# A change to a kernel

A Trainium2 kernel in raw Bass. Each change is traced through the code before it is run; then its result is given, and at the end why.

## The inputs

From the reference program:

~~~python
D_MODEL = 1024
BATCH = 1
SEQ = 512
DEPTH = 2
HEAD_DIM = 64
ROPE_DIM = HEAD_DIM // 4
ROPE_THETA = 500000.0
NORM_EPS = 1e-6
Q_BLOCK = 128
D_FF = 4 * D_MODEL
A_HEADS = 8
A_NOPE = HEAD_DIM - ROPE_DIM
A_KV_RANK = 256
IDX_HEADS = 8
IDX_DIM = 64
TOPK_MAX = 256
B_HEADS = 8
C_HEADS = 16
C_KV_GROUPS = 2
C_HPG = C_HEADS // C_KV_GROUPS
CMP_LEN = 32
CMP_STRIDE = 16
CMP_HIDDEN = 2 * HEAD_DIM
SEL_LEN = 64
SEL_N_MAX = 16
WINDOW = 512
N_BRANCH = 3
FORCE_SCORE = 1e4
AB_WIDTHS = (A_HEADS * HEAD_DIM, A_KV_RANK, ROPE_DIM, IDX_HEADS * IDX_DIM, IDX_DIM, IDX_HEADS,
             B_HEADS * HEAD_DIM, B_HEADS * HEAD_DIM, B_HEADS * HEAD_DIM, B_HEADS)
AB_IN = sum(AB_WIDTHS)
C_WIDTHS = (C_HEADS * HEAD_DIM,) + (C_KV_GROUPS * HEAD_DIM,) * 6 + (C_HEADS * N_BRANCH,)
C_IN = sum(C_WIDTHS)
MIX_WIDTH_AB = (A_HEADS + B_HEADS) * HEAD_DIM
MIX_WIDTH_C = C_HEADS * HEAD_DIM
N_EVEN = (DEPTH + 1) // 2
N_ODD = DEPTH // 2
DEPTH_2 = 1
CHUNK = 64
DA_HEADS = 4
DA_HEAD_DIM = 64
def setup_inputs(seed=0):
    out = dict(first_inputs(seed))
    for name, value in second_inputs(seed + 1).items():
        if name != "x":
            out[name + "_2"] = value
    return out
def setup_inputs(seed=0):
    import zlib
    import numpy as np
    out = dict(_drawn_inputs(seed))
    spreads = {}
    factors = {'a_kv_norm': 5.487,
     'a_kidx_norm': 2.954,
     'c_pe_k': 25.96,
     'c_pe_v': 5.017,
     'qn_g_2': 8.0,
     'kn_g_2': 5.425,
     'lam_q1_2': 5.761,
     'lam_k1_2': 5.164,
     'lam_q2_2': 10.753,
     'lam_k2_2': 2.804,
     'subln_g_2': 15.058,
     'sb_out_g_2': 13.511,
     'b_router_g_2': 21.704,
     'b_router_e_2': 23.264,
     'g_ffn_2': 5.74}
    for name, (base, spread) in spreads.items():
        noise = np.random.default_rng([zlib.crc32(name.encode()), seed]).standard_normal(out[name].shape)
        drawn = base * np.exp(spread * noise) if base else spread * noise
        out[name] = __import__('jax').numpy.asarray(drawn.astype(out[name].dtype))
    for name, factor in factors.items():
        out[name] = (out[name] * factor).astype(out[name].dtype)
    return out
~~~

## The kernel

This version passes the check below. Parts that the changes do not touch are left out, as marked.

~~~python
from contextlib import ExitStack
import numpy as np
import concourse.bass as bass
from concourse import mybir
from concourse.alu_op_type import AluOpType as ALU
F32 = mybir.dt.float32
I32 = mybir.dt.int32
U32 = mybir.dt.uint32
ACT = mybir.ActivationFunctionType
AX = mybir.AxisListType
P = 128
T = 512
# ... lines 13 to 15 left out
NB = T // P
D_FF = 4096
FT = D_FF // P
# ... lines 19 to 21 left out
RING = 6
HD = 64
# ... lines 24 to 27 left out
NE, NG, EPG = 32, 4, 8
# ... lines 29 to 31 left out
PIECES = 6
SLOTS = 15
LAST = 3
LATE = 7
BUCKETS = 32
LV = 640
# ... lines 38 to 46 left out
CH_2 = CH_M1 + 2 * FT
CH_2O = CH_2 + N_2
N_CH = CH_2O + N_O
MLP = [("up", 0), ("up", 1), ("down", 0), ("up", 2), ("down", 1), ("up", 3), ("down", 2), ("down", 3)]
SCALED = {"ab": 0, "m0": N_AB, "c": N_AB + FT, "m1": N_AB + FT + N_C, "2": N_AB + 2 * FT + N_C, "end": N_AB + 2 * FT + N_C + N_2}
PAIRS = {"ab": 0, "abo": 4, "m0": 8, "h0": 12, "c": 28, "co": 32, "m1": 36, "h1": 40, "2": 56, "2o": 60}
def shape_constants():
# ... lines 54 to 94 left out
    rel = np.arange(LV) - (T - 1)
# ... lines 96 to 110 left out
        self.at, w = {}, 0
# ... lines 112 to 128 left out
def lay_out(i):
# ... lines 130 to 133 left out
    aq, ckv, akr, aqi, aki, awi, bq, bk, bv, bf = np.cumsum([0, 512, 256, 16, 512, 64, 8, 512, 512, 512])
# ... lines 135 to 171 left out
    row = lambda v: np.broadcast_to(v.reshape(1, -1), (P, v.size))
# ... lines 173 to 188 left out
class Signals(dict):
    def __init__(self, nc, stack):
        self.nc, self.stack = nc, stack
    def new(self, *names):
        for n in names:
            self[n] = self.stack.enter_context(self.nc.semaphore(n))
class Chain:
    def __init__(self, sem):
        self.sem, self.n = sem, 0
    def link(self, ins):
        ins.then_inc(self.sem, 1)
        self.n += 1
        return self.n
class Channel:
    def __init__(self, bank, filled, emptied):
        self.bank, self.filled, self.emptied = bank, filled, emptied
        self.n, self.at = 0, {}
    def end(self, ins, name):
        ins.then_inc(self.filled, 1)
        self.n += 1
        self.at[name] = self.n
class Core:
    def __init__(self, nc, t, cpack, vpack, out, stack):
        self.nc, self.t, self.cpack, self.vpack, self.out, self.stack = nc, t, cpack, vpack, out, stack
        self.pe, self.act, self.dve, self.pool, self.sp = nc.tensor, nc.scalar, nc.vector, nc.gpsimd, nc.sync
# ... lines 214 to 223 left out
    def const(self, name):
        return self.cpack.view(self.consts, name)
    def vec(self, name):
        return self.vpack.view(self.vecs, name)
def signals(k):
    s = k.s
    s.new("x_in0", "x_in1", "x_in2", "x_in3", "vecs_in", "consts_in", "tables_in", *(f"ring_in{j}" for j in range(RING)))
    s.new("gains_in", "eps_ready", "u_ready", "h_ready", "prod_done", "first_out", "shared", "combined", "ws_ready", "us_ready", "scaled")
    s.new("sum_square_g", "sums_ready_g", "fin_log", "fin_sum")
    s.new("act_chain", "dve_chain", "square_ready", "square_used", "root_ready", "sum_square", "sums_ready")
    s.new("filled6", "emptied6", "filled7", "emptied7", "roped")
    s.new("wu_in", "ck_ready", "ki_normed", "gate_abs", "gate_log", "cum_ready", "cum_in")
    s.new("idx_done", "idx_read", "idx_added")
    s.new("lg_done", "masked", "exp_done", "t_done", "turned0", "turned1")
# ... lines 238 to 244 stand in the diff
    nc, sb = k.nc, k.sb
    k.x = sb("x", [P, KT, T])
# ... lines 247 to 256 left out
    k.bank = [k.stack.enter_context(nc.psum_tensor(f"bank{b}", [P, T], F32)).ap() for b in range(8)]
# ... lines 258 to 263 stand in the diff
    k.m1 = [sb(f"first{q}", [P, HT], stack=k.dense) for q in range(2)]
    k.u3 = [sb(f"third{q}", [P, HT], stack=k.dense) for q in range(2)]
    k.us = {}
    with ExitStack() as st:
        soft_buffers(k, st)
        k.y = sb("y_ab", [P, N_AB + 1, T], stack=st)
        k.us["ab"] = quarters(k.eb, 3)
# ... lines 271 to 274 left out
        k.vd = sb("v_dsa", [P, NB, T], stack=st)
# ... lines 276 to 281 stand in the diff
    with ExitStack() as st:
# ... lines 283 to 309 left out
    with ExitStack() as st:
        soft_buffers(k, st)
        k.y2 = sb("y_2", [P, N_2, T], stack=st)
        k.nt = [sb(f"norm_root{b}", [P, T], stack=st) for b in range(2)]
        k.sg = sb("subln_s", [P, 1], stack=st)
        k.gq = sb("gq_s", [P, 1], stack=st)
# ... lines 316 to 322 stand in the diff
    k.yscr = nc.dram_tensor("y_pairs", [4 * T, D // 2], F32, kind="Internal").ap()
    k.scr = nc.dram_tensor("bias_scratch", [4, P * LV], F32, kind="Internal").ap()
def quarters(ap, n):
    return [ap[:, 2 * i:2 * i + 2, :].rearrange("p a (h t) -> p (a h) t", t=HT) for i in range(n)]
def exp_buffers(k, st):
    k.eb = k.sb("exps", [P, 6, T], stack=st)
    k.E = [k.eb[:, b, :] for b in range(6)]
# ... lines 330 to 340 left out
        k.act_own, k.dve_own = Chain(k.s["act_chain"]), Chain(k.s["dve_chain"])
# ... lines 342 to 348 left out
AQ, AQI, BQ, BK, CKV, MI, MF, BV = 0, 4, 8, 12, 16, 18, 19, 20
KC, KS, KW, VC, VS, VW, GL = 8, 9, 10, 11, 12, 13, 14
DQ, DK, DV, SQ, SK, SV = 0, 4, 8, 12, 16, 20
# ... lines 352 to 382 left out
    pe, s, ch = k.pe, k.s, k.ch7
# ... lines 384 to 395 left out
    pe, s, ch = k.pe, k.s, k.ch7
# ... lines 397 to 401 left out
    pe, s, ch = k.pe, k.s, k.ch6
# ... lines 403 to 408 left out
    at = {1: 0, 6: 2, 7: 4, 5: 6, 2: 1, 4: 3, 3: 5} if n in OPENING else {1: 0, 6: 1, 7: 2, 5: 3, 2: 4, 4: 5, 3: 6}
# ... lines 410 to 413 left out
def pe_block(k, c, tile, sums, at=None, order=(0, 1, 2, 3), mid=None):
# ... lines 415 to 423 left out
        for ch in k.channels:
            pe.wait_ge(ch.emptied, ch.n)
    pe.wait_ge(s[f"ring_in{c % RING}"], 16 * (c // RING + 1))
    pe.wait_ge(s[f"ring_in{(c + 1) % RING}"], 16 * ((c + 1) // RING + 1))
# ... lines 428 to 441 left out
        for bank, w, x in four:
# ... lines 443 to 461 left out
def pe_out(k, first, name, order=(0, 1, 2, 3)):
# ... lines 463 to 480 left out
def pe_turn(k, ch, name, tiles):
    pe = k.pe
    pe.wait_ge(ch.emptied, ch.n)
    for m, src in enumerate(tiles):
        ins = pe.transpose(ch.bank[:, m * P:(m + 1) * P], src, k.const("ident"))
    ch.end(ins, name)
def pe_ab_prepare(k):
# ... lines 488 to 490 left out
    pe.wait_ge(s["scaled"], SCALED["m0"])
# ... lines 492 to 505 left out
    pe, y, ch = k.pe, k.y, k.ch7
# ... lines 507 to 511 left out
    pe, y, ch = k.pe, k.y, k.ch7
# ... lines 513 to 536 left out
def pe_soft(k):
    pe, s = k.pe, k.s
    pe.wait_ge(s["idx_read"], 24)
    pe.wait_ge(s["cum_in"], 16 * 16)
    for step in range(len(SOFT) + 4):
# ... lines 542 to 547 stand in the diff
            pe_k_dsa(k, m + 1)
        if m < 4 and at == 2:
            pe_v_dsa(k, m)
        if 0 <= step - 2 < len(SOFT):
# ... lines 552 to 559 stand in the diff
    if n >= 2:
        pe.wait_ge(s["masked"], 2 * (n - 1))
# ... lines 562 to 577 left out
def gate_rows(m, a, n, first=0):
    at = HD * a + 32 * (m % 2) + first
# ... lines 580 to 592 left out
    pe, s, ch = k.pe, k.s, k.ch6
# ... lines 594 to 603 left out
    pe, s, ch = k.pe, k.s, k.ch7
# ... lines 605 to 610 left out
def pe_c_prepare(k):
    pe, s, y = k.pe, k.s, k.yc
    pe.wait_ge(s["scaled"], SCALED["m1"])
# ... lines 614 to 619 left out
        ch = k.channels[x]
# ... lines 621 to 641 left out
        m, at = divmod(step, 8)
# ... lines 643 to 677 left out
    pe, s, ch = k.pe, k.s, k.ch6
# ... lines 679 to 691 left out
    pe, ch = k.pe, k.ch7
# ... lines 693 to 698 left out
    pe, s, ch = k.pe, k.s, k.ch7
# ... lines 700 to 712 left out
def pe_norm_tiles(k, name, kinds):
    pe, s = k.pe, k.s
    for i, kind in enumerate(kinds):
        n, ch = len(k.square_free), k.channels[i % 2]
        pe.wait_ge(s["square_ready"], n + 1)
        pe.wait_ge(ch.emptied, ch.n)
        ch.end(pe.matmul(ch.bank, k.const(kind), k.sqp[n % 2], start=True, stop=True), (name, i))
        k.square_free.append((ch.filled, ch.n))
# ... lines 721 to 737 stand in the diff
        if step < len(DA):
            pe_da_logits(k, step)
# ... lines 740 to 745 left out
def pe_da_logits(k, n):
# ... lines 747 to 750 left out
    for a in range(2):
        r = slice(a * HD, (a + 1) * HD)
        pe.matmul(logits_bank(k, n, a)[:, 0:P * (b + 1)], k.y2[r, DQ + h, b * P:(b + 1) * P], k.y2[r, DK + h, 0:P * (b + 1)],
                  start=True, stop=True).then_inc(s["d_lg_done"], 1)
def pe_da_turn(k, n):
# ... lines 756 to 761 stand in the diff
    for j in range(b + 1):
        ins = pe.transpose(k.bank[4 + n % 2][:, j * P:(j + 1) * P], e[:, j * P:(j + 1) * P], k.const("ident"))
    ins.then_inc(s["d_t_done"], 1)
def pe_da_values(k, n):
    pe, s, ch = k.pe, k.s, k.ch6
# ... lines 767 to 774 left out
    pe, ch = k.pe, k.ch7
# ... lines 776 to 806 left out
        for a, ch in enumerate(k.channels):
# ... lines 808 to 856 left out
def act_square_sum(k, nth, i, t):
    act, s = k.act, k.s
    act.wait_ge(s["sums_ready"], 7 * nth + (max(1, i - 2) if i >= 2 else 0))
    act.activation(k.sqp[i % 2], k.x[:, t, :], ACT.Square).then_inc(s["sum_square"], 1)
# ... lines 861 to 864 left out
def act_square(k, src):
# ... lines 866 to 868 left out
    act.activation(k.sqp[n % 2], src, ACT.Square).then_inc(k.s["square_ready"], 1)
    k.squares += 1
def act_root(k, name, ch, src, dst, n):
    act = k.act
    act.wait_ge(ch.filled, ch.at[name])
    act.activation(dst, src, ACT.Ln, bias=k.eps[0:dst.shape[0]], scale=1.0 / n).then_inc(ch.emptied, 1)
    act.wait_ge(ch.emptied, ch.at[name])
    act.activation(dst, dst, ACT.Exp, scale=-0.5).then_inc(k.s["root_ready"], 1)
    k.roots += 1
    k.root_at[name] = k.roots
def act_take(k, ch, name, dst, src):
    k.act.wait_ge(ch.filled, ch.at[name])
    k.act.copy(dst, src).then_inc(ch.emptied, 1)
def act_project(k, first, n, y, root):
    for j in range(0, n, 2):
# ... lines 884 to 889 stand in the diff
    act.wait_ge(ch.filled, ch.at["norm_fin"])
    act.activation(log, ch.bank, ACT.Ln, bias=k.eps, scale=1.0 / D).then_inc(ch.emptied, 1)
    act.wait_ge(ch.emptied, ch.at["norm_fin"])
    act.activation(mean, log, ACT.Exp, scale=-1.0).then_inc(s["fin_log"], 1)
    act.wait_ge(k.ch6.emptied, k.ch6.at["norm_a2"])
# ... lines 895 to 906 left out
        for t, at in ((2 * i + 1, 1), (2 * i, 2)):
# ... lines 908 to 914 left out
def act_square_g(k, i, t):
# ... lines 916 to 918 left out
    act.activation(k.sqg[i % 2], k.x[:, t, :], ACT.Square, scale=k.vec("g_fin")[:, t:t + 1]).then_inc(s["sum_square_g"], 1)
def act_mlp(k, first, layer, root):
    act, s = k.act, k.s
    for i, (kind, q) in enumerate(MLP[:-1]):
        for j in range(0, KT, 2):
# ... lines 924 to 929 left out
            if kind == "up":
                for a in (1, 0):
                    act.wait_ge(s["scaled"], SCALED[f"m{layer}"] + KT * q + j + 2 - a)
                    act.activation(k.hs[q % 2][:, j + a, :], k.rc[a], ACT.Square).then_inc(s["h_ready"], 1)
def act_ab_prepare(k):
    act, s, y = k.act, k.s, k.y
    act.wait_ge(s["scaled"], SCALED["m0"])
# ... lines 937 to 965 left out
    at = P * (10 * a + b * (b + 1) // 2)
# ... lines 967 to 977 left out
def act_soft(k):
# ... lines 979 to 984 stand in the diff
            act_take(k, k.ch7, ("v_dsa", m), k.vd[:, m, :], k.ch7.bank)
# ... lines 986 to 988 left out
        if 0 <= n < len(SOFT):
            w = P * (SOFT[n][2] + 1)
            if n:
# ... lines 992 to 997 stand in the diff
            act_take(k, k.ch7, ("store", kind, m), k.u[:, m + (4 if kind == "fox" else 0), :], k.ch7.bank)
def act_c_prepare(k):
    act, s, y = k.act, k.s, k.yc
    wins = y[:, VC, :].rearrange("p (n l) -> p l n", l=CMP_STRIDE)
    act.wait_ge(s["scaled"], SCALED["m1"])
# ... lines 1003 to 1012 left out
    for x, ch in ((0, k.ch7), (1, k.ch6)):
# ... lines 1014 to 1019 left out
        m, at = divmod(step, 8)
# ... lines 1021 to 1033 left out
def nsa_weights_free(k, eng, n):
    m, x, b = NSA[n]
    if b == 0 and m and x == 0:
        eng.wait_ge(k.s["c_weighed"], m)
    if b == 0 and m and x == 1:
        eng.wait_ge(k.ch6.filled, k.ch6.at["nsa", m - 1])
def act_nsa_turned(k, n):
# ... lines 1041 to 1043 left out
    for a in range(2):
        act.wait_ge(s["c_t_done"], 2 * n + a + 1)
        act.copy(k.ceT[x][a][:, 0:b + 1, b * P:(b + 1) * P],
# ... lines 1047 to 1062 stand in the diff
        act.wait_ge(k.ch7.emptied, k.ch7.at["sb_store", 3])
    for i in range(len(tiles) + 1):
        if i < len(tiles):
            act_square(k, tiles[i])
        if i:
            if i >= 3:
                act.wait_ge(s[used], i - 2)
            act_root(k, (name, i - 1), k.channels[(i - 1) % 2], k.channels[(i - 1) % 2].bank, k.nt[(i - 1) % 2], sizes[i - 1])
def act_da(k):
    act, s = k.act, k.s
    for step in range(len(DA) + 4):
# ... lines 1074 to 1076 left out
        if 0 <= n < len(DA) and n % 2 == 0:
            w = P * (DA[n][1] + 1)
            if n >= 2:
                act.wait_ge(k.ch6.filled, k.ch6.at["da", n - 2])
# ... lines 1081 to 1108 left out
def vector_program(k):
# ... lines 1110 to 1113 left out
    dve.tensor_tensor(k.gfa, k.vec("g_fin"), k.vec("g_a2"), ALU.mult).then_inc(s["eps_ready"], 1)
# ... lines 1115 to 1121 left out
    dve.wait_ge(s["vecs_in"], 16)
    dve.wait_ge(s["tables_in"], 16)
# ... lines 1124 to 1141 left out
def dve_weights(k, c):
# ... lines 1143 to 1150 left out
    dve.wait_ge(s[f"ring_in{c % RING}"], 16 * (c // RING + 1))
    dve.wait_ge(s[f"ring_in{(c + 1) % RING}"], 16 * ((c + 1) // RING + 1))
# ... lines 1153 to 1191 left out
def dve_outputs(k, c, first, second, mid=None):
    dve, s, own, n = k.dve, k.s, k.dve_own, c // 2
# ... lines 1194 to 1203 left out
def dve_last_output(k, c, first):
    dve, s, n = k.dve, k.s, c // 2
    dve.wait_ge(k.dve_own.sem, k.first_at)
    dve.wait_ge(s["prod_done"], 7 * n + 7)
    dve.tensor_tensor(first[:, HT:T], first[:, HT:T], block_parts(k, n)[3], ALU.add).then_inc(s["combined"], 1)
def dve_take(k, ch, name, dst, src):
    k.dve.wait_ge(ch.filled, ch.at[name])
    k.dve.tensor_copy(dst, src).then_inc(ch.emptied, 1)
def dve_project(k, first, n, y, name):
    dve, s = k.dve, k.s
    for j in range(0, n, 2):
        c = first + j
        dve_weights(k, c + 2)
        dve_outputs(k, c, y[:, j, :], y[:, j + 1, :], (lambda: dve_fin_mean(k)) if name == "norm_a2" and j == 0 else None)
        dve.wait_ge(s["root_ready"], k.root_at[name])
        dve.wait_ge(s["combined"], 2 * (c // 2) + 1)
        dve.tensor_tensor(y[:, j + 1, :], y[:, j + 1, :], k.rs, ALU.mult).then_inc(s["scaled"], 1)
        dve_last_output(k, c, y[:, j, :])
        dve.wait_ge(s["combined"], 2 * (c // 2) + 2)
# ... lines 1223 to 1228 stand in the diff
    dve.wait_ge(s["fin_log"], 1)
    dve.wait_ge(ch.filled, ch.at["norm_a2"])
# ... lines 1231 to 1237 left out
def dve_add(k, c, j):
    dve, s, own, n = k.dve, k.s, k.dve_own, c // 2
    part, u2, u3 = block_parts(k, n), k.m1[n % 2], k.u3[n % 2]
    first, second = k.x[:, j, :], k.x[:, j + 1, :]
    top, bottom = slice(0, HT), slice(HT, T)
    dve.wait_ge(s["first_out"], n + 1)
    dve.wait_ge(own.sem, own.link(dve.tensor_tensor(first[:, top], first[:, top], u2, ALU.add)))
# ... lines 1245 to 1259 left out
    dve.tensor_tensor(first[:, bottom], first[:, bottom], part[3], ALU.add).then_inc(s["combined"], 1)
# ... lines 1261 to 1276 left out
def dve_mlp(k, first, layer, name):
    dve, s = k.dve, k.s
    behind = None
    for i, (kind, q) in enumerate(MLP[:-1]):
        for j in range(0, KT, 2):
# ... lines 1282 to 1288 left out
            if kind == "up":
# ... lines 1290 to 1293 left out
                dve.scalar_tensor_tensor(k.rc[1], k.rc[1], 0.0, k.rs, ALU.max, ALU.mult).then_inc(s["scaled"], 1)
                dve_last_output(k, c, k.rc[0])
                dve.wait_ge(s["combined"], 2 * (c // 2) + 2)
                dve.scalar_tensor_tensor(k.rc[0], k.rc[0], 0.0, k.rs, ALU.max, ALU.mult).then_inc(s["scaled"], 1)
# ... lines 1298 to 1300 left out
def dve_rope(k, ch, name, src):
    dve, own = k.dve, k.dve_own
# ... lines 1303 to 1305 left out
    dve.wait_ge(ch.filled, ch.at["rope", name])
# ... lines 1307 to 1310 left out
def dve_ab_prepare(k):
    dve, s, y, own = k.dve, k.s, k.y, k.dve_own
    z, a, c = k.gz
    dve.wait_ge(s["scaled"], SCALED["m0"])
    dve.wait_ge(own.sem, own.link(dve.tensor_scalar(z, y[0:8, MF, :], k.vec("b_f")[0:8], None, ALU.add)))
    dve.scalar_tensor_tensor(a, z, -1.0, z, ALU.mult, ALU.min).then_inc(s["gate_abs"], 1)
    dve.wait_ge(k.ch6.filled, k.ch6.at["w_idx"])
# ... lines 1318 to 1325 left out
    dve.scalar_tensor_tensor(mi[0:HD], mi[0:HD], k.vec("g_ki")[0:HD], k.sums[0:HD], ALU.mult, ALU.mult).then_inc(s["ki_normed"], 1)
# ... lines 1327 to 1333 left out
    dve.wait_ge(own.sem, own.link(dve.tensor_tensor_scan(c, k.const("ones")[0:8, 0:1].to_broadcast([8, T]), a, 0.0, ALU.mult, ALU.add)))
# ... lines 1335 to 1371 left out
    dve, own = k.dve, k.dve_own
# ... lines 1373 to 1377 left out
        at[b] = own.link(dve.match_replace(scores, top, scores, TAKEN))
    else:
        at[b] = own.link(dve.max(top, scores))
def dve_soft(k):
    dve, s, own = k.dve, k.s, k.dve_own
# ... lines 1383 to 1396 left out
        m, at = divmod(step, 4)
# ... lines 1398 to 1407 left out
        for j, at in ((2, 22), (3, 23), (0, 29), (1, len(SOFT) + 3)):
# ... lines 1409 to 1424 left out
def dve_soft_out(k, n):
    dve, s, own = k.dve, k.s, k.dve_own
    if 0 <= n < len(SOFT):
# ... lines 1428 to 1436 left out
        dve.tensor_tensor(by_head(k.on[m % 2][:, b, :]), by_head(k.ch6.bank[:, 0:P]),
                          inv.unsqueeze(2).to_broadcast([P, 2, HD]), ALU.mult).then_inc(k.ch6.emptied, 1)
def dve_c_prepare(k):
    dve, s, y, own = k.dve, k.s, k.yc, k.dve_own
    dve.wait_ge(s["scaled"], SCALED["m1"])
    g = k.gt
    dve.wait_ge(k.ch6.filled, k.ch6.at["gates"])
    dve.tensor_tensor(g, k.ch6.bank.rearrange("p (b f) -> p b f", f=P)[:, :, 0:48],
                      k.vec("b_gate").unsqueeze(1).to_broadcast([P, NB, 48]), ALU.add).then_inc(k.ch6.emptied, 1)
# ... lines 1446 to 1482 left out
    dve.wait_ge(k.ch6.filled, k.ch6.at["k_cmp"])
    dve.tensor_copy(k.kc[0:HD, 0, :], k.ch6.bank[0:HD, 0:32])
    dve.tensor_copy(k.kc[HD:P, 1, :], k.ch6.bank[HD:P, 0:32]).then_inc(k.ch6.emptied, 1)
    dve.wait_ge(k.ch7.filled, k.ch7.at["v_cmp"])
# ... lines 1487 to 1492 left out
        m, at = divmod(step, 8)
# ... lines 1494 to 1511 left out
    dve, s, own = k.dve, k.s, k.dve_own
# ... lines 1513 to 1522 left out
def dve_cmp_logits(k, m):
    dve, s, own, pc = k.dve, k.s, k.dve_own, k.pc
    mx, sm = cmp_columns(k, m)
    dve.wait_ge(k.ch7.filled, k.ch7.at["cmp", m])
# ... lines 1527 to 1530 left out
    dve.tensor_tensor(pc, pc, mx.unsqueeze(2).to_broadcast([P, 8, 32]), ALU.subtract).then_inc(s["cmp_shifted"], 1)
def dve_cmp_weights(k, m):
    dve, s, own, pc = k.dve, k.s, k.dve_own, k.pc
# ... lines 1534 to 1542 left out
    dve.tensor_tensor(pc, pc, sm.unsqueeze(2).to_broadcast([P, 8, 32]), ALU.mult).then_inc(s["cmp_weights"], 1)
def dve_2_prepare(k):
    dve, s, y, own = k.dve, k.s, k.y2, k.dve_own
    dve.wait_ge(s["scaled"], SCALED["end"])
    lam, lt = k.small[:, 400:404], k.ET[0][:, 0:P]
    lv = k.vec("lam").rearrange("p (s x) -> p s x", s=2)
    dve.wait_ge(own.sem, own.link(dve.tensor_tensor(lt, lv[:, 0, :], lv[:, 1, :], ALU.mult)))
# ... lines 1550 to 1570 stand in the diff
def dve_da(k):
    dve, s = k.dve, k.s
    dve.wait_ge(k.dve_own.sem, k.lam_at)
    for step in range(len(DA) + 4):
# ... lines 1575 to 1581 left out
        if 0 <= n < len(DA) and n % 2:
            w = P * (DA[n][1] + 1)
            if n >= 2:
                dve.wait_ge(k.ch6.filled, k.ch6.at["da", n - 2])
# ... lines 1586 to 1588 left out
        if 0 <= n < len(DA):
            h, b = DA[n]
            if b == 0 and h >= 2:
                dve.wait_ge(k.ch7.filled, k.ch7.at["da_store", h - 2])
            dve_take(k, k.ch6, ("da", n), k.on[h % 2][:, b, :], k.ch6.bank[:, 0:P])
def dve_da_mix(k, n):
    dve, s, own = k.dve, k.s, k.dve_own
# ... lines 1596 to 1605 left out
    dve, s, own = k.dve, k.s, k.dve_own
# ... lines 1607 to 1622 left out
        for a, ch in enumerate(k.channels):
# ... lines 1624 to 1628 left out
    sp = sp_tile(k, a, j)[:, 0:w]
# ... lines 1630 to 1638 left out
def sync_program(k):
    sp, s, t = k.sp, k.s, k.t
    gains = slice(0, k.vpack.at["b_gate"][0])
    sp.dma_start(k.vecs[:, gains], t["vecs"][:, gains]).then_inc(s["gains_in"], 16)
    for c in range(N_CH):
# ... lines 1644 to 1649 left out
        if c == 4:
            first = slice(0, k.cpack.at["rope_c"][0])
            sp.dma_start(k.consts[:, first], t["consts"][:, first]).then_inc(s["consts_in"], 16)
        sp.dma_start(k.ring[c % RING], weights_of(k, c)).then_inc(s[f"ring_in{c % RING}"], 16)
        if c == RING - 1:
            others = slice(k.vpack.at["b_gate"][0], k.vpack.width)
            sp.dma_start(k.vecs[:, others], t["vecs"][:, others]).then_inc(s["vecs_in"], 16)
            rest = slice(k.cpack.at["rope_c"][0], k.cpack.width)
            sp.dma_start(k.consts[:, rest], t["consts"][:, rest]).then_inc(s["tables_in"], 16)
            sp.dma_start(k.wuv, t["w_uv"]).then_inc(s["wu_in"], 16)
        if c == CH_ABO + RING - 1:
# ... lines 1661 to 1664 left out
            sp.wait_ge(s["cum_ready"], 1)
            for h in range(8):
# ... lines 1667 to 1672 stand in the diff
            for n in "vk":
# ... lines 1674 to 1685 stand in the diff
def moe_buffers(k):
    s = k.s
    k.dense.close()
    s.new("router_in", *(f"w_in{j}" for j in range(SLOTS) if j >= len(W_IN) and not 0 <= j - SLOTS + LATE < RING))
    s.new("routed", "route_shifted", "route_exp")
    s.new("h_turned", "h_copied0", "h_copied1", "h_stored", "x_turned", "x_copied0", "x_copied1")
    s.new("counted_in", "counted", "count_ready")
# ... lines 1693 to 1717 left out
    k.xtok = k.u.rearrange("p k t -> p (k t)").rearrange("p (b d) -> p b d", b=NB)
    k.htok = [k.xtok[:, b, :] for b in range(NB)]
    k.rtok = k.small[:, 480:496]
def moe(k):
# ... lines 1722 to 1731 left out
    for eng in (k.pe, k.act, k.dve, k.pool, k.sp):
        eng.wait_ge(s["count_ready"], 1)
# ... lines 1734 to 1739 left out
                nc.multi_engine_barrier(list(nc.engines), sems_to_clear=k.f_sems)
    nc.end_ifs()
# ... lines 1742 to 1748 stand in the diff
def piece_in(k, j):
    late = j - SLOTS + LATE
    if 0 <= late < RING:
        return k.s[f"ring_in{late}"], 16 * ((N_CH - late + RING - 1) // RING)
    return (k.s[W_IN[j]], 16) if j < len(W_IN) else (k.s[f"w_in{j}"], 0)
def load_piece(k, e, i):
    g = TURN[e, i]
    landed, before = piece_in(k, g % SLOTS)
    k.sp.dma_start(k.w[g % SLOTS], k.t["experts"][e, i]).then_inc(landed, 16)
def wait_piece(k, e, i):
    g = TURN[e, i]
    landed, before = piece_in(k, g % SLOTS)
    k.pe.wait_ge(landed, before + 16 * (g // SLOTS + 1))
def moe_sync(k):
# ... lines 1763 to 1769 stand in the diff
            sp.wait_ge(s["combined"], N_CH)
        if g == SLOTS - 2:
            for b in range(NB):
                sp.wait_ge(s["h_copied0"], b + 1)
                sp.wait_ge(s["h_copied1"], b + 1)
# ... lines 1775 to 1788 stand in the diff
    pe, s = k.pe, k.s
# ... lines 1790 to 1800 left out
    before = k.hN[:, 0:n_b + NE]
# ... lines 1802 to 1817 left out
    pe, s, ch = k.pe, k.s, k.ch7
# ... lines 1819 to 1843 left out
def pe_meta(k, e):
# ... lines 1845 to 1850 left out
    if e >= NE - LAST:
        if e > NE - LAST:
            pe.wait_ge(s["last_ready"], e - NE + LAST)
# ... lines 1854 to 1875 left out
def pe_expert(k, e):
# ... lines 1877 to 1879 left out
    if e < NE:
# ... lines 1881 to 1883 left out
        for i in range(4):
# ... lines 1885 to 1887 left out
            ins.then_inc(s["w_used"], 1)
# ... lines 1889 to 1904 left out
    if e:
# ... lines 1906 to 1908 left out
        for i in range(2):
# ... lines 1910 to 1912 left out
            ins.then_inc(s["w_used"], 1)
LAST_BANKS = ((1, 3), (6, 7))
def pe_last(k, e):
    pe, s, q = k.pe, k.s, e - NE + LAST
    pe.wait_ge(s["o_done"], e + 1)
    pe.wait_ge(s["last_ready"], LAST)
    pe.wait_ge(s["idx_ready"], NE)
    for b in range(NB):
        for a in range(2):
            i = 2 * (NB * q + b) + a
            r = slice(a * CAP, (a + 1) * CAP)
            if i >= 4:
                pe.wait_ge(s["last_done"], i - 3)
            ins = pe.matmul(k.bank[LAST_BANKS[b % 2][a]], k.ST[q][r, b * P:(b + 1) * P], k.oN[e % SETS][r, :], start=True, stop=True)
            ins.then_inc(s["last_out"], 1)
def moe_scalar(k):
# ... lines 1929 to 1946 left out
    for e in range(NE + 1):
        if e == 0:
            act_gathered(k, 0)
        if e < NE:
            act.wait_ge(s["w_used"], up_used(e))
# ... lines 1952 to 1967 left out
def act_tokens(k, blocks):
    act, s = k.act, k.s
    for b in blocks:
        for h in range(2):
# ... lines 1972 to 1984 stand in the diff
def dve_slots(k, e):
# ... lines 1986 to 1988 left out
    if e > NE - LAST:
        dve.wait_ge(s["last_turned"], e - NE + LAST)
# ... lines 1991 to 1994 left out
def dve_indices(k, e):
    dve, s, own, j = k.dve, k.s, k.dve_own, e % (2 * SETS)
# ... lines 1997 to 2003 left out
    if e >= NE - LAST:
        dve.wait_ge(s["last_turned"], e - NE + LAST + 1)
        dve.tensor_copy(k.ST[e - NE + LAST], k.bank[6]).then_inc(s["last_ready"], 1)
def moe_vector(k):
# ... lines 2008 to 2014 left out
    for e in range(NE):
        dve.wait_ge(s["w_used"], up_used(e))
# ... lines 2017 to 2031 left out
        if e == NE - 2:
            dve.wait_ge(s["x_copied0"], NB)
# ... lines 2034 to 2047 stand in the diff
    dve.wait_ge(s["paired"], 2 * NB)
def dve_last(k, e):
    dve, s, q = k.dve, k.s, e - NE + LAST
    for b in range(NB):
        for a in range(2):
            i = 2 * (NB * q + b) + a
# ... lines 2054 to 2059 stand in the diff
    dve, own = k.dve, k.dve_own
    bc = lambda v: v.unsqueeze(2).to_broadcast([P, NB, n])
    dve.wait_ge(own.sem, own.link(dve.tensor_tensor(tmp, values, bc(best), ALU.is_equal)))
    dve.wait_ge(own.sem, own.link(dve.tensor_tensor(tmp, tmp, k.const("rev8")[:, 0:n].unsqueeze(1).to_broadcast([P, NB, n]), ALU.mult)))
    dve.wait_ge(own.sem, own.link(dve.tensor_reduce(mr, tmp, AX.X, ALU.max)))
    dve.wait_ge(own.sem, own.link(dve.tensor_tensor(onehot, tmp, bc(mr), ALU.is_equal)))
def dve_route(k):
    dve, s, own = k.dve, k.s, k.dve_own
# ... lines 2068 to 2071 left out
    tmp8, pr, oh1, oh2, p2 = k.eight
# ... lines 2073 to 2078 left out
    before = k.hN[:, 0:(NB + 1) * NE].rearrange("p (b e) -> p b e", e=NE)
# ... lines 2080 to 2085 left out
    for b in range(NB):
        scaled = own.link(dve.scalar_tensor_tensor(k.lg[:, b, :], k.bank[b][:, 0:n], k.rtok[:, 4 * b:4 * b + 1], k.vec("b_router"),
                                                   ALU.mult, ALU.add))
    dve.wait_ge(own.sem, scaled)
# ... lines 2090 to 2093 left out
    dve.wait_ge(own.sem, own.link(dve.tensor_reduce(pr, big.rearrange("p b g e -> p b e g"), AX.X, ALU.add)))
    dve.wait_ge(own.sem, own.link(dve.tensor_reduce(m1, pr, AX.X, ALU.max)))
    dve.tensor_tensor(pr, pr, bc(m1, EPG), ALU.subtract).then_inc(s["route_shifted"], 1)
# ... lines 2097 to 2101 left out
    dve.wait_ge(own.sem, own.link(dve.tensor_reduce(sm, pr, AX.X, ALU.add)))
    dve.wait_ge(own.sem, own.link(dve.reciprocal(sm, sm)))
    dve.wait_ge(own.sem, own.link(dve.tensor_tensor(pr, pr, bc(sm, EPG), ALU.mult)))
    dve.wait_ge(own.sem, own.link(dve.tensor_reduce(m1, pr, AX.X, ALU.max)))
    dve_first_of_equals(k, oh1, pr, m1, tmp8, mr, EPG)
    own.link(dve.tensor_tensor(a1, big, e8(oh1), ALU.mult))
    dve.wait_ge(own.sem, own.link(dve.scalar_tensor_tensor(p2, oh1, -2.0, pr, ALU.mult, ALU.add)))
# ... lines 2109 to 2132 left out
    dve, own, n_b = k.dve, k.dve_own, NB * NE
# ... lines 2134 to 2136 left out
def moe_pool(k):
    pool, s = k.pool, k.s
    pool.wait_ge(s["zeroed"], 64)
# ... lines 2140 to 2158 left out
def fallback(k, e, c):
    pe, act, dve, sp, s = k.pe, k.act, k.dve, k.sp, k.s
    own, done, half = Chain(s["f_dve"]), Chain(s["f_pe"]), EH // 2
# ... lines 2162 to 2181 left out
    pe.wait_ge(s["f_w"], 16 * (PIECES + NB))
# ... lines 2183 to 2212 left out
    act.activation(o, k.bank[5], ACT.Copy, scale=mt[:, 2:3]).then_inc(s["f_act"], 1)
    pe.wait_ge(s["f_act"], 6)
    put = [turned, turned]
    for b in range(NB):
        for a in range(2):
# ... lines 2218 to 2221 left out
            xt = k.xtok[:, b, a * T:(a + 1) * T]
            put[a] = own.link(dve.tensor_tensor(xt, xt, k.bank[a], ALU.add))
    dve.wait_ge(own.sem, own.n)
def moe_out(k):
# ... lines 2226 to 2232 stand in the diff
    import concourse.bacc as bacc
    from concourse.bass_utils import run_bass_kernel_spmd
# ... lines 2235 to 2244 left out
~~~

## The check

Each version is built for the chip and then run in the instruction-level simulator with its race detector on. The run must end, and the outputs must be finite and agree with the reference within bounds. A version can fail by a data race, a semaphore race, a deadlock, NaN or inf, wrong values, a read of memory that it has not written, or a refusal by the build. The simulator fills memory that was never written with NaN and refuses most reads of bytes that still belong to an earlier tile.

## Change 1, to the kernel above

~~~diff
--- before.py
+++ after.py
@@ -238,7 +238,7 @@
     s.new("c_lg_done", "c_masked", "c_exp_done", "c_scaled", "c_t_done", "c_turned0", "c_turned1", "c_weighed")
     s.new("gates_exp", "cmp_k_in", "cmp_v_in", "cmp_2_in", "win_zero")
     s.new("win_v", "win_k", "hid_z", "hid_exp", "hid_ready", "cmp_shifted", "cmp_exp", "cmp_weights")
-    s.new("zeroed", "row_out", "bias_in", "lam_dot", "lam_exp", "qk_normed")
+    s.new("zeroed", "row_out", "bias_in", "lam_dot", "lam_exp", "qk_normed", "qk_square", "filled4", "emptied4", "filled5", "emptied5")
     s.new("d_lg_done", "d_masked", "d_exp_done", "d_mixed", "d_t_done", "d_turned0", "d_turned1")
     s.new("z_done", "z_read", "z_abs", "z_log", "sp_ready", "later_done", "z_less", "a_ready", "o_normed")
 def buffers(k):
@@ -258,6 +258,7 @@
     k.ch6 = Channel(k.bank[6], k.s["filled6"], k.s["emptied6"])
     k.ch7 = Channel(k.bank[7], k.s["filled7"], k.s["emptied7"])
     k.channels = [k.ch6, k.ch7]
+    k.turns = [Channel(k.bank[b], k.s[f"filled{b}"], k.s[f"emptied{b}"]) for b in (4, 5)]
     k.dense = k.stack.enter_context(ExitStack())
     k.ring = [sb(f"ring{j}", [P, KT, P], stack=k.dense) for j in range(RING)]
     k.ws = [[sb(f"w_sum{q}{i}", [P, KT // 2, P], stack=k.dense) for i in range(3)] for q in range(2)]
@@ -276,6 +277,7 @@
         k.kd = sb("k_dsa", [P, NB, T], stack=st)
         k.add = k.y[:, BV + 2:BV + 5, :]
         k.wsc = sb("w_idx", [P, NB, 8], stack=st)
+        k.row = [k.y[:, AQI:AQI + 4, :].rearrange("p b t -> p (b t)")[:, LV * (h % 3):LV * (h % 3 + 1)] for h in range(4)]
         k.gz = [ap.rearrange("p k m -> p (k m)")[0:8] for ap in k.ws[1]]
         k.frs = [k.rs, k.sums]
         k.fls = k.y[:, BV:BV + 2, :]
@@ -316,7 +318,7 @@
         k.vda = sb("v_da", [P, NB, T], stack=st)
         k.vsb = sb("v_sb", [P, NB, T], stack=st)
         k.bf = sb("bias", [P, 4, T], stack=st)
-        k.row = [k.eb.rearrange("p b t -> p (b t)")[:, LV * h:LV * (h + 1)] for h in range(4)]
+        k.qsq = [v[:, m, :] for v in (k.vda, k.vsb) for m in range(4)]
         k.us["2"] = quarters(k.eb, 3)
         k.us["2o"] = (quarters(k.vsb, 2) + quarters(k.bf, 2))[0:3]
     k.hscr = nc.dram_tensor("h_tokens", [2 * T, D // 2], F32, kind="Internal").ap()
@@ -542,6 +544,8 @@
         if step < len(SOFT):
             pe_soft_logits(k, step)
         m, at = divmod(step, 4)
+        if 1 <= m <= 4 and at == 0:
+            pe_row(k, m - 1, 1)
         if m < 4 and at == 1:
             pe_rope(k, k.ch7, ("aq", m), k.y[:, AQ + m, :])
         if m in (1, 2) and at == 0:
@@ -552,8 +556,18 @@
             pe_soft_turn(k, step - 2)
         if 0 <= step - 3 < len(SOFT):
             pe_soft_values(k, step - 3)
+        if m < 4 and at == 3:
+            pe_row(k, m, 0)
         if 0 <= step - 4 < len(SOFT) and SOFT[step - 4][2] == NB - 1:
             pe_store(k, step - 4)
+def pe_row(k, h, q):
+    pe, s, ch = k.pe, k.s, k.ch7
+    w = T if q == 0 else LV - T
+    pe.wait_ge(s["tables_in"], 16)
+    pe.wait_ge(s["vecs_in"], 16)
+    pe.wait_ge(ch.emptied, ch.n)
+    ch.end(pe.matmul(ch.bank[:, 0:w], k.vec("rel")[0:BUCKETS, h * P:(h + 1) * P],
+                     k.const("buckets")[0:BUCKETS, q * T:q * T + w], start=True, stop=True), ("row", h, q))
 def pe_soft_logits(k, n):
     pe, s = k.pe, k.s
     kind, m, b = SOFT[n]
@@ -721,17 +735,15 @@
 def pe_2_prepare(k):
     pe, s, y = k.pe, k.s, k.y2
     pe.wait_ge(s["scaled"], SCALED["end"])
-    pe.wait_ge(s["tables_in"], 16)
-    for h in range(4):
-        for q, ch in enumerate(k.channels):
-            w = T if q == 0 else LV - T
-            pe.wait_ge(ch.emptied, ch.n)
-            ch.end(pe.matmul(ch.bank[:, 0:w], k.vec("rel")[0:BUCKETS, h * P:(h + 1) * P],
-                             k.const("buckets")[0:BUCKETS, q * T:q * T + w], start=True, stop=True), ("row", h, q))
-    for i, (name, first) in enumerate((("v_da", DV), ("v_sb", SV))):
-        for b in range(NB):
-            pe_turn(k, k.channels[b % 2], (name, b), [y[:, first + m, b * P:(b + 1) * P] for m in range(4)])
-    pe_norm_tiles(k, "qk", ["pair_ones"] * 8)
+    for i in range(8):
+        ch = k.channels[i % 2]
+        pe.wait_ge(s["qk_square"], i + 1)
+        pe.wait_ge(ch.emptied, ch.n)
+        ch.end(pe.matmul(ch.bank, k.const("pair_ones"), k.qsq[i], start=True, stop=True), ("qk", i))
+        if i >= 4:
+            pe_turn(k, k.turns[i % 2], ("v_da", i - 4), [y[:, DV + m, (i - 4) * P:(i - 3) * P] for m in range(4)])
+    for b in range(NB):
+        pe_turn(k, k.turns[b % 2], ("v_sb", b), [y[:, SV + m, b * P:(b + 1) * P] for m in range(4)])
     pe.wait_ge(s["qk_normed"], 8)
 def pe_da(k):
     for step in range(len(DA) + 4):
@@ -756,6 +768,8 @@
     pe, s = k.pe, k.s
     h, b = DA[n]
     pe.wait_ge(s["d_mixed"], n + 1)
+    if n < 2:
+        pe.wait_ge(k.turns[n].emptied, k.turns[n].n)
     if n >= 2:
         pe.wait_ge(s[f"d_turned{n % 2}"], n // 2)
     e = k.E[(2 * n) % 6]
@@ -884,6 +898,10 @@
         act_first(k, first + j, y[:, j, 0:HT])
         if j == 0:
             root()
+        if first == CH_2 and 2 <= j <= 8:
+            k.act.wait_ge(k.s["scaled"], SCALED["2"] + j)
+            for t in (j - 2, j - 1):
+                k.act.activation(k.qsq[t], y[:, t, :], ACT.Square).then_inc(k.s["qk_square"], 1)
 def act_fin_roots(k):
     act, s, ch = k.act, k.s, k.ch7
     log, mean = k.rt
@@ -979,6 +997,8 @@
     act, s = k.act, k.s
     for step in range(len(SOFT) + 4):
         m, at = divmod(step, 4)
+        if 1 <= m <= 4 and at == 0:
+            act_take(k, k.ch7, ("row", m - 1, 1), k.row[m - 1][:, T:LV], k.ch7.bank[:, 0:LV - T])
         if m in (1, 2) and at == 1:
             act_take(k, k.ch7, ("k_dsa", m + 1), k.kd[:, m + 1, :], k.ch7.bank)
         if m < 4 and at == 3:
@@ -992,6 +1012,10 @@
                 act.wait_ge(k.ch6.filled, k.ch6.at["soft", n - 1])
             act.wait_ge(s["t_done"], 2 * n + 1)
             act.copy(k.ET[0][:, 0:w], k.bank[4][:, 0:w]).then_inc(s["turned0"], 1)
+        if m < 4 and at == 3:
+            if m == 3:
+                act.wait_ge(s["row_out"], 16)
+            act_take(k, k.ch7, ("row", m, 0), k.row[m][:, 0:T], k.ch7.bank)
         n = step - 4
         if 0 <= n < len(SOFT) and SOFT[n][2] == NB - 1:
             kind, m, b = SOFT[n]
@@ -1047,16 +1071,15 @@
                  k.bank[4 + a][:, 0:P * (b + 1)].rearrange("p (j t) -> p j t", t=P)).then_inc(s[f"c_turned{a}"], 1)
 def act_2_prepare(k):
     act, s, y = k.act, k.s, k.y2
-    for h in range(4):
-        act_take(k, k.ch6, ("row", h, 0), k.row[h][:, 0:T], k.ch6.bank)
-        act_take(k, k.ch7, ("row", h, 1), k.row[h][:, T:LV], k.ch7.bank[:, 0:LV - T])
     act.wait_ge(s["scaled"], SCALED["end"])
     act.wait_ge(s["lam_dot"], 1)
     act.activation(k.small[:, 400:402], k.small[:, 400:402], ACT.Exp).then_inc(s["lam_exp"], 1)
-    for name, v in (("v_da", k.vda), ("v_sb", k.vsb)):
-        for b in (0, 2):
-            act_take(k, k.ch6, (name, b), v[:, b, :], k.ch6.bank)
-    act_norm_tiles(k, "qk", [y[:, DQ + m, :] for m in range(8)], [HD] * 8, "qk_normed")
+    for i in range(8):
+        if i >= 2:
+            act.wait_ge(s["qk_normed"], i - 1)
+        act_root(k, ("qk", i), k.channels[i % 2], k.channels[i % 2].bank, k.nt[i % 2], HD)
+    for b in range(NB):
+        act_take(k, k.turns[b % 2], ("v_sb", b), k.vsb[:, b, :], k.turns[b % 2].bank)
 def act_norm_tiles(k, name, tiles, sizes, used):
     act, s = k.act, k.s
     if name == "o2":
@@ -1223,6 +1246,9 @@
         dve.tensor_tensor(y[:, j, :], y[:, j, :], k.rs, ALU.mult).then_inc(s["scaled"], 1)
         if name == "norm_a2" and j == 6:
             dve_fin(k)
+        if name == "norm_a2" and j == 10:
+            dve.wait_ge(s["bias_in"], 64)
+            k.bias_at = k.dve_own.link(dve.tensor_tensor(k.bf, k.bf, k.const("chunked").unsqueeze(1).to_broadcast([P, 4, T]), ALU.add))
 def dve_fin_mean(k):
     dve, s, ch = k.dve, k.s, k.ch6
     log, mean = k.rt
@@ -1550,21 +1576,19 @@
     dve.tensor_reduce(lam[:, 0:2], lt.rearrange("p (s x) -> p s x", s=2), AX.X, ALU.add).then_inc(s["lam_dot"], 1)
     own.link(dve.tensor_scalar(k.sg, k.vec("subln"), 1.0 - LAMBDA_INIT, None, ALU.mult))
     gains = own.link(dve.tensor_scalar(k.gq, k.vec("g_qn"), SCALE, None, ALU.mult))
-    for name, v in (("v_da", k.vda), ("v_sb", k.vsb)):
-        for b in (1, 3):
-            dve_take(k, k.ch7, (name, b), v[:, b, :], k.ch7.bank)
     dve.wait_ge(s["lam_exp"], 1)
     dve.wait_ge(own.sem, own.link(dve.tensor_tensor(lam[:, 2:3], lam[:, 0:1], lam[:, 1:2], ALU.subtract)))
     k.lam_at = own.link(dve.tensor_scalar(lam[:, 3:4], lam[:, 2:3], LAMBDA_INIT, None, ALU.add))
     dve.wait_ge(own.sem, gains)
     dve_norm_tiles(k, "qk", [y[:, DQ + m, :] for m in range(8)], [k.gq] * 4 + [k.vec("g_kn")] * 4, "qk_normed")
-    dve.wait_ge(s["bias_in"], 64)
-    dve.wait_ge(own.sem, own.link(dve.tensor_tensor(k.bf, k.bf, k.const("chunked").unsqueeze(1).to_broadcast([P, 4, T]), ALU.add)))
+    dve.wait_ge(own.sem, k.bias_at)
 def dve_norm_tiles(k, name, tiles, gains, done):
     dve, s = k.dve, k.s
     for i, src in enumerate(tiles):
         dve.wait_ge(s["root_ready"], k.root_at[name, i])
         dve.scalar_tensor_tensor(src, src, gains[i][:, 0:1], k.nt[i % 2], ALU.mult, ALU.mult).then_inc(s[done], 1)
+        if name == "qk" and i >= 4:
+            dve_take(k, k.turns[i % 2], ("v_da", i - 4), k.vda[:, i - 4, :], k.turns[i % 2].bank)
         if name == "o2" and i % 2:
             dve.wait_ge(s[done], i + 1)
             dve_input_sums(k, lambda t: k.u[:, t, :], k.us["2o"], i // 2)
@@ -1667,6 +1691,12 @@
                 m, a = divmod(h, 2)
                 sp.dma_start(k.frs[m // 2][gate_rows(m, a, 1)], k.gz[1][h:h + 1]).then_inc(s["cum_in"], 16)
                 sp.dma_start(k.fls[gate_rows(m, a, 1, 1), m // 2, :], k.gz[0][h:h + 1]).then_inc(s["cum_in"], 16)
+            for h in range(4):
+                sp.wait_ge(k.ch7.emptied, k.ch7.at["row", h, 1])
+                sp.dma_start(k.scr[h].rearrange("(p c) -> p c", c=LV), k.row[h]).then_inc(s["row_out"], 16)
+                if h == 0:
+                    sp.wait_ge(s["row_out"], 16)
+            sp.wait_ge(s["row_out"], 64)
             for q in range(4):
                 sp.dma_start(k.yscr.rearrange("(q p c) d -> q p (c d)", q=4, p=P)[q], t["zeros"]).then_inc(s["zeroed"], 16)
         if c == CH_C + RING:
@@ -1674,12 +1704,7 @@
                 sp.dma_start(k.cw1[n], t[f"cmp_{n}1"]).then_inc(s[f"cmp_{n}_in"], 16)
             sp.dma_start(k.ck2, t["cmp_k2"]).then_inc(s["cmp_2_in"], 16)
             sp.dma_start(k.cv2, t["cmp_v2"]).then_inc(s["cmp_2_in"], 16)
-        if c == CH_2O + RING - 1:
-            for h in range(4):
-                sp.wait_ge(k.ch7.emptied, k.ch7.at["row", h, 1])
-                sp.wait_ge(k.ch6.emptied, k.ch6.at["row", h, 0])
-                sp.dma_start(k.scr[h].rearrange("(p c) -> p c", c=LV), k.row[h]).then_inc(s["row_out"], 16)
-            sp.wait_ge(s["row_out"], 64)
+        if c == CH_2 + RING:
             for h in range(4):
                 src = k.scr[h, P - 1:P - 1 + P * (LV - 1)].rearrange("(p c) -> p c", c=LV - 1)[:, 0:T]
                 sp.dma_start(k.bf[:, h, :], src).then_inc(s["bias_in"], 16)
@@ -1742,7 +1767,9 @@
     moe_out(k)
 FALLBACK = ("f_w", "f_pe", "f_act", "f_dve")
 ORDER = [(e, i) for r in range(NE + 1) for e, i in [(r, 0), (r, 1), (r, 2), (r, 3), (r - 1, 4), (r - 1, 5)] if 0 <= e < NE]
-TURN = {p: g for g, p in enumerate(ORDER)}
+PAIRS_AT = len(ORDER) - 2
+TURN = {p: g + (NB if g >= PAIRS_AT else 0) for g, p in enumerate(ORDER)}
+USED = {p: g + 1 for g, p in enumerate(ORDER)}
 W_IN = ("x_in0", "x_in1", "x_in2", "x_in3", "cmp_k_in", "cmp_v_in")
 def piece(k, e, i):
     return TURN[e, i] % SLOTS
@@ -1763,7 +1790,9 @@
     sp, s = k.sp, k.s
     sp.wait_ge(s["o_normed"], 8)
     sp.dma_start(k.wr, k.t["router"]).then_inc(s["router_in"], 16)
-    for g in range(PIECES * NE):
+    for g, (e, i) in enumerate(ORDER):
+        if g == PAIRS_AT:
+            sync_pairs(k)
         if g == SLOTS - LATE:
             sp.wait_ge(s["prod_done"], 7 * N_CH // 2)
         if g == SLOTS - 3:
@@ -1775,14 +1804,16 @@
                 sp.dma_start(k.hscr.rearrange("(t a) d -> t (a d)", a=2)[b * P:(b + 1) * P, :], k.htok[b]).then_inc(s["h_stored"], 16)
             sp.wait_ge(s["routed"], 1)
             sp.wait_ge(s["h_turned"], 2 * NB)
-        if g >= SLOTS:
-            sp.wait_ge(s["w_used"], g - SLOTS + 1)
-        load_piece(k, *ORDER[g])
+        if TURN[e, i] >= SLOTS:
+            sp.wait_ge(s["w_used"], TURN[e, i] - SLOTS + 1)
+        load_piece(k, e, i)
+def sync_pairs(k):
+    sp, s = k.sp, k.s
     for j in range(SETS):
         sp.wait_ge(s[f"scattered{j}"], 16 * len(range(j, NE - LAST, SETS)))
     y = k.yscr.rearrange("(t c) d -> t (c d)", c=4)
     for b in range(NB):
-        g = PIECES * NE + b
+        g = PAIRS_AT + b
         sp.wait_ge(s["w_used"], g - SLOTS + 1)
         sp.dma_start(k.w[g % SLOTS], y[b * P:(b + 1) * P, :]).then_inc(s[f"pairs_in{b}"], 16)
 def moe_tensor(k):
@@ -1972,13 +2003,13 @@
             act.wait_ge(s["x_turned"], 2 * b + h + 1)
             act.copy(k.xtok[:, b, h * T:(h + 1) * T], k.bank[TOKEN_BANKS[b % 2][h]]).then_inc(s[f"x_copied{h}"], 1)
 def up_used(e):
-    return TURN[e, 3] + 1
+    return USED[e, 3]
 def act_gathered(k, e):
     k.act.wait_ge(k.s["g_turned"], e + 1)
     k.act.copy(k.xT[e % 2].rearrange("p c a t -> p (c a t)"), k.bank[0]).then_inc(k.s["g_copied"], 1)
 def act_out(k, e):
     act, s, j = k.act, k.s, e % SETS
-    act.wait_ge(s["w_used"], TURN[e, 5] + 1)
+    act.wait_ge(s["w_used"], USED[e, 5])
     if e >= SETS:
         act.wait_ge(s[f"scattered{j}"], 16 * (e // SETS))
     act.activation(k.oN[j], k.bank[5], ACT.Copy, scale=k.mt[e % (2 * SETS)][:, 2:3]).then_inc(s["o_done"], 1)
@@ -2034,14 +2065,15 @@
             dve.wait_ge(s["x_copied1"], NB)
             dve_last(k, NE - 3)
     dve_last(k, NE - 2)
+    dve_pairs(k)
     dve_last(k, NE - 1)
-    dve_pairs(k)
+    dve.wait_ge(s["last_done"], 2 * NB * LAST)
 def dve_pairs(k):
     dve, s = k.dve, k.s
-    dve.wait_ge(s["last_done"], 2 * NB * LAST)
+    dve.wait_ge(s["last_done"], 2 * NB * (LAST - 1))
     for b in range(NB):
         dve.wait_ge(s[f"pairs_in{b}"], 16)
-        pr, o = k.w[(PIECES * NE + b) % SLOTS], k.xtok[:, b, :]
+        pr, o = k.w[(PAIRS_AT + b) % SLOTS], k.xtok[:, b, :]
         dve.tensor_tensor(o, o, pr[:, 0:D], ALU.add).then_inc(s["paired"], 1)
         dve.wait_ge(s["paired"], 2 * b + 1)
         dve.tensor_tensor(o, o, pr[:, D:], ALU.add).then_inc(s["paired"], 1)
@@ -2054,6 +2086,8 @@
             xt = k.xtok[:, b, a * T:(a + 1) * T]
             if q:
                 dve.wait_ge(s["last_done"], i - 2 * NB + 1)
+            if q == 2:
+                dve.wait_ge(s["paired"], 2 * b + 2)
             dve.wait_ge(s["last_out"], i + 1)
             dve.tensor_tensor(xt, xt, k.bank[LAST_BANKS[b % 2][a]], ALU.add).then_inc(s["last_done"], 1)
 def dve_first_of_equals(k, onehot, values, best, tmp, mr, n):
@@ -2226,7 +2260,7 @@
     sp, act, s = k.sp, k.act, k.s
     for b in range(NB):
         eng = (sp, act)[b % 2]
-        eng.wait_ge(s["paired"], 2 * (b + 1))
+        eng.wait_ge(s["last_done"], 2 * NB * (LAST - 1) + 2 * (b + 1))
         eng.dma_start(k.out[b * P:(b + 1) * P, :], k.xtok[:, b, :]).then_inc(s["out_done"], 16)
     sp.wait_ge(s["out_done"], 16 * NB)
 def kernel(**inputs):
~~~

### Trace

1. The diff, in order.
 - Semaphores: `qk_square` and filled/emptied 4 and 5 are new.
 - `k.turns` makes channels of banks 4 and 5.
 - `k.row` moves from `k.eb` to `k.y[:, AQI:AQI+4]`, three slots of 640 columns. `k.qsq` aliases the tiles of `k.vda` and `k.vsb`.
 - `pe_soft` and `act_soft` gain the bias-row matmuls and takes on bank 7.
 - `pe_2_prepare`, `act_2_prepare`, `dve_2_prepare` and `dve_norm_tiles` are reshaped. `pe_da_turn` gains a wait.
 - `act_project` makes the squares. `dve_project` adds `chunked` to `k.bf` at j == 10.
 - SP stores the rows at `CH_ABO + RING - 1` and loads the bias at `CH_2 + RING`.
 - MoE: the pair loads come before the last two pieces. `TURN` and `USED` split. `dve_pairs` precedes the last `dve_last`. `moe_out` waits on `last_done`.

2. Row extents. Slot h%3 ends at column 640, 1280 or 1920, of 4*512 = 2048. The matmul has w = 512, then 640-512 = 128, and reads buckets 0:512 and 512:640. Each output fits one bank. `tables_in` and `vecs_in` are both waited for. This closes.

3. Do the bank 7 takes come in the order PE fills them? For group m of four steps, PE fills: at 0, row(m-1,1) then k_dsa; at 1, rope; at 2, v_dsa; at 3, row(m,0) then the store. ACT takes row(m-1,1) at 0, k_dsa at 1, then v_dsa, row(m,0) and the store at 3. DVE takes the rope. The orders agree.
 Trip step 7: PE's row(1,0) waits for v_dsa, which ACT takes at the start of its step 7. PE's store waits for row(1,0), which ACT takes after a turn copy whose transpose PE issued earlier in the step. Step 16: row(3,1) waits for the store of step 15, taken at the end of ACT's step 15. No cycle shows.

4. Slot 0 is used again by row 3. ACT does `act.wait_ge(s["row_out"], 16)` at m == 3. SP issues row 0 after `emptied` reaches at["row",0,1] and itself waits for 16 before row 1. So 16 can only mean row 0. The full 16 means landed data, as the Trainium skill's DMA page states. The final wait for 64 counts all four stores. SP at this point holds back chunks from `CH_ABO + RING` on, needed after the soft stage, so ACT's wait does not close a ring.

5. Is the AQI region free? The index queries are read by PE before `pe.wait_ge(s["idx_read"], 24)`. ACT's row write follows a later matmul's completion, and matmuls complete in order. Another tenant during the soft steps could be the quarters for "abo", which DVE fills at steps 22, 23, 29 and the end. Their definition is left out, and DVE has no wait on `row_out` in the printed lines. This stays open without evidence of an overlap.
 Later tenants of y's memory: chunks from `CH_ABO + 6` load after `row_out` 64, so the buffers that the MLP's own blocks are the first to write come after the row reads.

6. The bias load. SP waited for `row_out` 64 before any later transfer, so DRAM is written before the read. The last element read is within 127 + 128*639 = 81919 of 81920. At `c == CH_2 + RING` the ring load needs the slot of chunk CH_2 free, so PE has finished the MLP before it and `k.bf`'s old bytes are dead. DVE at j == 10 waits for 64 = 4 * 16, and SP needs nothing of DVE's trip 10 to issue these. `k.bias_at` is a chain value waited for at the end of the prepare. This closes.

7. Squares. At j = 2, 4, 6, 8 ACT waits for base+2, +4, +6, +8 and squares tiles (0,1) to (6,7). DVE scales j+1 then j, so each count covers both tiles. DVE's trip 0 needs `root()`, which ACT issued at j == 0, so there is no cycle. DVE rewrites y tile i only after root i, which follows the PE read of square i. This closes.

8. vda and vsb hold squares first. `v_da` 0 overwrites qsq[0] after its transpose, issued behind qk 4. `v_sb` b overwrites qsq[4+b] after a transpose behind qk 7. In-order matmul completion closes both.

9. Channels 4 and 5. The first use waits for 0, yet PE has waited for `SCALED["end"]`, after which DVE has combined the last pair's parts. Transposes 0..3 of v_da alternate banks 4, 5, 4, 5. PE's third waits for DVE's take at i = 4, which needs root 4, whose matmul is already issued. v_sb 0 waits for count 2 of channel 4. ACT takes v_sb after all eight roots, and PE's final qk_normed wait does not hold those roots. `pe_da_turn` n = 0 and 1 waits for count 4 in each channel, covering v_da and v_sb writes and the banks. While ACT makes the roots it reads banks 6 and 7 and DVE reads 4 and 5, so no bank conflict arises between these reads.

10. Norm bookkeeping. The name ("qk", i) matches `k.root_at[name, i]`. nt[i%2] is rewritten by ACT after `qk_normed` i-1, so tile i-2 is done. The removed `act_square` and `square_free` entries go away on both sides, 8 each. `lam_exp` still follows `lam_dot`.

11. MoE turns. len(ORDER) = 192, so PAIRS_AT = 190. The pairs take turns 190..193, slots 10..13, waiting for `w_used` 176..179, which frees turns 175..178. Pieces (31,4) and (31,5) take turns 194 and 195, slots 14 and 0, waiting for 180 and 181. `wait_piece` wants 194//15+1 = 13 loads of slot 14 and 195//15+1 = 14 of slot 0; both counts hold, since no pair turn uses these slots. `USED` keeps the old thresholds.

12. Does the earlier pair load deadlock? It waits for the scatters of experts 0..28, whose pieces lie before g = 190. PE reaches expert 31's down pieces after SP passes this. No cycle.

13. DVE tail. `dve_pairs` waits for `last_done` 16. PE's i = 16..19 need 13..16; i = 20 needs 17, which DVE gives after the pairs. At q == 2, DVE waits for `paired` 2b+2 and for i-7, which orders each xt add. `moe_out` waits for 18, 20, 22, 24, the second add of block b. This closes.

14. `paired` 8 no longer implies that expert 31 is finished. Whether the fallback path leans on it is in lines left out, and so is whether it runs on this input. The new closing wait for `last_done` 24 covers DVE.

15. Semaphores: five more, and the names printed for the dense part stay near a hundred. The stack gains no SBUF buffer.

16. Weighing. No printed line gives a fault. The riskiest new access is the row data in the AQI tiles; it closes on `idx_read` 24 before and `row_out` 64 after, leaving only unseen aliases. The forecast is a pass, with a data race as the remaining risk.

Verdict before the run: it passes the check (chance of passing: 70 in 100).

### Result

The version passed the check.

## Why change 1 passed

A near version deadlocked:

~~~text
DeadlockException: Deadlock detected!
simulate(): machine quiescent with 19 timeline(s) still parked — deadlock:
  Core 0: PE waits for ACT, ACT waits for PE.
  The program has branches, so an instruction said to be still to come may never run.
  Core 0: PE is stuck at I-617 (Matmult, kernel.py:511): emptied7 (Sem138) is 12 and must be >= 13. ACT I-6569 (TensorCopy, kernel.py:895) would add 1, but comes 2 instructions after I-6566, where ACT is stuck; 75 more instructions would add to it.
[cut]
~~~

From that version to this one:

~~~diff
--- before.py
+++ after.py
@@ -998,4 +998,6 @@
     for step in range(len(SOFT) + 4):
         m, at = divmod(step, 4)
+        if 1 <= m <= 4 and at == 0:
+            act_take(k, k.ch7, ("row", m - 1, 1), k.row[m - 1][:, T:LV], k.ch7.bank[:, 0:LV - T])
         if m in (1, 2) and at == 1:
             act_take(k, k.ch7, ("k_dsa", m + 1), k.kd[:, m + 1, :], k.ch7.bank)
@@ -1011,6 +1013,4 @@
             act.wait_ge(s["t_done"], 2 * n + 1)
             act.copy(k.ET[0][:, 0:w], k.bank[4][:, 0:w]).then_inc(s["turned0"], 1)
-        if 1 <= m <= 4 and at == 0:
-            act_take(k, k.ch7, ("row", m - 1, 1), k.row[m - 1][:, T:LV], k.ch7.bank[:, 0:LV - T])
         if m < 4 and at == 3:
             if m == 3:
~~~

The easiest place to break is bank 7 in steps 4 and 8. There PE runs `pe_row(k, m - 1, 1)`, then fills the `k_dsa` tile on the same bank, and only then issues `pe_soft_turn(k, step - 2)`. The `k_dsa` fill has to wait until ACT has emptied the row. ACT therefore must not wait for that step's turn before it takes the row. The line that holds is `act_take(k, k.ch7, ("row", m - 1, 1), ...)`, placed ahead of `act.wait_ge(s["t_done"], 2 * n + 1)`.

The near version differs only in having this take after the turn copy. Its run reports PE at I-617, with `emptied7` at 12 and 13 needed. The add would come from ACT's I-6569, two instructions past I-6566, where ACT is stuck. I-617 is likely the `k_dsa` matmul of step 4, I-6569 the row take, and I-6566 the `t_done` wait in front of the turn copy. PE would signal `t_done` only behind I-617.

The deciding rule comes from the code and the message: each engine runs its own stream in order, so a take that frees a bank must precede any wait on work that PE issues after refilling it. The take of `("row", m, 0)` can stay after the turn copy, since PE issues `pe_row(k, m, 0)` after the turn.

On a chip. No chip run of this version is shown, and a pass in the simulator leaves that open.

The trace in hindsight. The forecast was right. Step 3 decides it, but only in part. It lists "at 0, row(m-1,1) then k_dsa" and finds the orders equal, yet it runs only steps 7 and 16 by hand. It never places ACT's row take against the `t_done` wait in step 4, which is where the near version stopped. Equal take order on bank 7 is also true of that near version, so this reason alone does not close the risk.

Step 5 left open a DVE write into the AQI tiles and rested on unprinted definitions; step 14 left the fallback open. The pass settles step 5's doubt for the simulator's race detector on this input; whether the fallback branch ran is not shown.

To carry over. When a fill of a shared PSUM bank is added between others in a software pipeline, run by hand each step where two fills meet, and check that the consumer's take stands before any of its waits on work the producer issues after the second fill.
